# A change to a kernel

A Trainium2 kernel in Tile for eight cores. Each change is traced through the code before it is run; then its result is given, and at the end why.

## The inputs

From the reference program:

~~~python
D_MODEL = 1024
BATCH = 1
SEQ = 512
DEPTH = 2
DEC_BATCH = 1
DEC_SEQ = 256
PAST_LEN = 128
GRID_W = 64
HEAD_DIM = 64
ROPE_THETA = 10000.0
NORM_EPS = 1e-6
Q_BLOCK = 128
A_Q_HEADS = 4
A_KV_HEADS = 2
CONV_CH = 256
CONV_WIDTH = 31
C_Q_HEADS = 4
C_KV_HEADS = 2
WINDOW = 128
GLA_HEADS = 4
GLA_DK = 64
GLA_DV = 64
GLA_RANK = 16
GLA_TAU = 16.0
GLA_CHUNK = 64
N_BRANCH = 4
BRANCH_W = 256
N_EXPERTS = 16
EXPERT_FF = 1024
EC_CAPACITY = 2
PLE_DIM = 256
A_COLS = (A_Q_HEADS + 2 * A_KV_HEADS) * HEAD_DIM
B_COLS = 2 * CONV_CH
C_COLS = (C_Q_HEADS + 2 * C_KV_HEADS) * HEAD_DIM
D_COLS = GLA_HEADS * (2 * GLA_DK + 2 * GLA_DV) + 2 * GLA_RANK
G_COLS = N_BRANCH * D_MODEL
IN_COLS = A_COLS + B_COLS + C_COLS + D_COLS + G_COLS
kernel_name = 'hybrid_parallel_encoder_ec_moe'
F32 = jnp.float32
~~~

The reference program's inputs, by name, type and shape, before any split over the cores:

~~~text
x_prompt: bfloat16 [1, 512, 1024]
x_sample: bfloat16 [1, 256, 1024]
p_prompt: bfloat16 [2, 1, 512, 256]
p_sample: bfloat16 [2, 1, 256, 256]
norm_mix: bfloat16 [2, 1024]
w_in: bfloat16 [2, 1024, 6688]
qk_norm: bfloat16 [2, 2, 64]
sink_logit: bfloat16 [2, 4]
conv_dw: bfloat16 [2, 31, 256]
conv_dw_b: bfloat16 [2, 256]
conv_ln_g: bfloat16 [2, 256]
conv_ln_b: bfloat16 [2, 256]
gla_w2: bfloat16 [2, 2, 16, 256]
gla_b2: bfloat16 [2, 2, 256]
gla_norm: bfloat16 [2, 64]
w_branch: bfloat16 [2, 4, 256, 1024]
w_out: bfloat16 [2, 1024, 1024]
norm_ffn: bfloat16 [2, 1024]
w_router: bfloat16 [2, 1024, 16]
w_gate_e: bfloat16 [2, 16, 1024, 1024]
w_up_e: bfloat16 [2, 16, 1024, 1024]
w_down_e: bfloat16 [2, 16, 1024, 1024]
norm_ple: bfloat16 [2, 1024]
w_ple_gate: bfloat16 [2, 1024, 1024]
w_ple_proj: bfloat16 [2, 256, 1024]
norm_final: bfloat16 [1024]
~~~

## The kernel

This version passes the check below. Parts that the changes do not touch are left out, as marked.

~~~python
import numpy as np
import ml_dtypes
import concourse.bass as bass
import concourse.tile as tile
from concourse import mybir
F32 = mybir.dt.float32
BF = mybir.dt.bfloat16
AF = mybir.ActivationFunctionType
ALU = mybir.AluOpType
AX = mybir.AxisListType
ADD, MUL, SUB, MAX, MIN = ALU.add, ALU.mult, ALU.subtract, ALU.max, ALU.min
PSUM = bass.MemoryType.PSUM
GROUPS = [list(range(8))]
SOFTPLUS = 'softplus_and_others'
NEG = -1.0e30
SHARD8 = ("core_a", "core_b", "hbm")
def input_shard_spec():
    return {
        "x_prompt": (None, SHARD8, None),
        "x_sample": (None, SHARD8, None),
        "p_prompt": (None, None, SHARD8, None),
        "p_sample": (None, None, SHARD8, None),
        "w_gate_e": (None, SHARD8, None, None),
        "w_up_e": (None, SHARD8, None, None),
        "w_down_e": (None, SHARD8, None, None),
    }
def _tables():
    t = {}
    f = np.float32
    blk = np.zeros((128, 128), f)
    blk[:64, :64] = 1.0 / 64
    blk[64:, 64:] = 1.0 / 64
    def cs(pos, dim):
        inv = f(10000.0) ** (-np.arange(0, dim, 2, dtype=f) / f(dim))
        ang = pos.astype(f)[:, None] * inv[None, :].astype(f)
        return np.cos(ang).astype(f), np.sin(ang).astype(f)
    cosk = np.zeros((2, 128, 768), f)
    sink = np.zeros((2, 128, 768), f)
    rot = np.zeros((2, 128, 128), f)
    col = 0
    for S in (512, 256):
        tt = np.arange(S)
        rc, rs = cs(tt // 64, 32)
        cc, c_s = cs(tt % 64, 32)
# ... lines 45 to 55 left out
    for b in (0, 64):
        for d in range(64):
            if d % 32 < 16:
                rot[0, b + d + 16, b + d] = -1.0
            else:
                rot[0, b + d - 16, b + d] = 1.0
            if d < 32:
                rot[1, b + d + 32, b + d] = -1.0
            else:
                rot[1, b + d - 32, b + d] = 1.0
    mask = np.zeros((2, 128, 896), f)
    mask[1] = np.where(np.abs(np.arange(896)[None, :] - 384 - np.arange(128)[:, None]) <= 128, 0, NEG)
    j = np.arange(128)[:, None]
    i = np.arange(128)[None, :]
    same = (j // 64) == (i // 64)
    maskg = np.stack([(same & (j <= i)), (same & (j >= i))]).astype(f)
    t["iota"] = np.repeat(np.arange(64, dtype=f)[None, :], 128, 0)
    lane = np.arange(128)[:, None]
    tie = np.full((128, 832), 1.1754944e-38, f)
    tie[:, :560][np.arange(560)[None, :] - 48 < 64 * (lane // 16) + lane % 16] = 0.0
    tie[:, 560:][np.arange(272)[None, :] - 16 < 32 * (lane // 16) + lane % 16] = 0.0
    t["tie"] = tie
    pk = np.zeros((8, 128, 624), f)
    for r in range(8):
        a, dirf = float(r % 2 == 0), float(r % 2 == 0)
        sc = pk[r, :, 0:16]
        sc[:, 0] = a
        sc[:, 1] = 1 - a
        sc[:, 2] = -NEG * a
        sc[:, 3] = dirf
        sc[:, 4] = 1 - dirf
        sc[:, 5] = 2 * dirf - 1
        sc[:64, 6] = -1.0 / 16
        sc[64:, 6] = 1.0 / 16
# ... lines 90 to 93 left out
        sc[:, 11] = -0.5 * a
        sc[:, 12] = sc[:, 7] - sc[:, 4]
        sc[0:16, 10] = dirf
        sc[16:32, 10] = 1 - dirf
        pk[r, :, 16:144] = rot[r % 2]
        pk[r, :, 144:272] = maskg[r % 2]
        pk[r, :, 272:400] = blk
        pk[r, :, 400:528] = 1.0 / 256
        for e in range(2):
            for q in range(3):
                pk[r, :, 528 + e * 48 + q * 16 + 2 * r + e] = 1.0
    t["pk"] = pk
    sl = np.zeros((8, 48, 256), f)
    for r in range(8):
        for q in range(3):
            for e in range(2):
                sl[r, q * 16 + 2 * r + e, e * 128:(e + 1) * 128] = 1.0
    t["sel"] = sl.astype(ml_dtypes.bfloat16)
    t["cs"] = np.concatenate([cosk, sink], axis=2)
    t["mask"] = mask.astype(ml_dtypes.bfloat16)
    t["id0"] = np.concatenate([np.eye(128, dtype=f), np.full((128, 128), 1.0 / 1024, f)], axis=1)
    t["idb"] = np.eye(128, dtype=f).astype(ml_dtypes.bfloat16)
    return t
def kernel(tc, ins, outs):
    nc = tc.nc
    V, SC, PE, GP, SY = nc.vector, nc.scalar, nc.tensor, nc.gpsimd, nc.sync
    tb = {k: nc.inline_tensor(v, name="tb_" + k) for k, v in _tables().items()}
    pid = SY.partition_id()
    kind = pid % 2
    head = pid // 2
    pidv = V.partition_id()
    from contextlib import ExitStack
    with ExitStack() as es:
        cst = es.enter_context(tc.tile_pool(name="cst", bufs=1))
        st = es.enter_context(tc.tile_pool(name="st", bufs=1))
        wk = es.enter_context(tc.tile_pool(name="wk", bufs=1))
        wp = es.enter_context(tc.tile_pool(name="wp", bufs=7))
        bg = es.enter_context(tc.tile_pool(name="bg", bufs=1))
        ps = es.enter_context(tc.tile_pool(name="ps", bufs=1, space=PSUM))
        uid = [0]
        def T(pool, shape, dt, tag, bufs=None):
            uid[0] += 1
            return pool.tile(shape, dt, name=f"{tag}_{uid[0]}", tag=tag, **({} if bufs is None else {"bufs": bufs}))
        def PA(dt=F32, n=512):
            return T(ps, [128, n], dt, "pa", 2)
        def PB(dt=F32, n=512):
            return T(ps, [128, n], dt, "pb", 1)
        def PG(dt=F32, n=512):
            return T(ps, [128, n], dt, "pg", 1)
        def P2():
            return T(ps, [128, 1024], F32, "p2", 2)
        cur = [None]
        def MX(shape, dt, tag, bufs=None):
            return T(cur[0], shape, dt, tag, bufs)
        def BG(shape, dt, tag, offset):
            uid[0] += 1
            return bg.tile(shape, dt, name=f"{tag}_{uid[0]}", tag=tag, offset=offset)
        def t768(p=128):
            return MX([p, 768], F32, "t768", 7)
        def n768(bufs=3):
            return T(wk, [128, 768], F32, "n768", 3)
        def kb(a, n=96):
            return a.unsqueeze(2).to_broadcast([a.shape[0], a.shape[1], n])
        def mb(a, k=8):
            return a.unsqueeze(1).to_broadcast([a.shape[0], k, a.shape[1]])
        def wtile():
            return T(wp, [128, 4096], BF, "w", 7)
        flight = []
        def chain(d):
            flight.append(d.ins)
            if len(flight) > 4:
                tc.add_manual_dep(d.ins, flight[-5].name, mybir.DependencyInfo(
                    mybir.DependencyClass.Sync, mybir.DependencyReason.DATA), reason="weight loads in flight")
        def wload(src, k, eng=None):
            w = wtile()
            c = src.shape[1]
            v = w[:, 0:k * c].rearrange("p (k c) -> p k c", k=k)
            sv = src.rearrange("(k p) c -> p k c", p=128)
            h = k // 4 if k * c > 2048 else k
            for o in range(0, k, h):
                chain(SY.dma_start(out=v[:, o:o + h], in_=sv[:, o:o + h]))
            return v
        def wload_head(l, first=None):
            w_in = ins["w_in"][l]
            z = T(wk, [128, 8, 32], BF, "wz", 1)
            c = (first or []) + [wload(w_in[:, a:a + 512], 8) for a in ((1536, 2048) if first else (0, 1024, 1536, 2048))]
            SY.dma_start(out=z[:], in_=w_in[:, 2560:2592].rearrange("(k p) c -> p k c", p=128))
            c.append(wload(w_in[:, 512:1024], 8))
            return c, z
# ... lines 183 to 185 left out
        def cload(name, shape, src, dt=F32, eng=None):
            x = cst.tile(shape, dt, name="c_" + name)
            (eng or SY).dma_start(out=x[:], in_=src)
            return x
        SC.preload_act_table_set("natural_log_exp_and_others")
        identb = cload("identb", [128, 128], tb["idb"][:, :], BF, SC)
        vr0 = st.tile([16, 128], BF, name="vr0")
        SC.dma_start(out=vr0[:], in_=ins["norm_mix"].rearrange("l (k p) -> (l k) p", p=128))
        id0 = cload("id0", [128, 256], tb["id0"][:, :], F32, SC)
        ident, o1024 = id0[:, 0:128], id0[:, 128:256]
        vr1 = st.tile([58, 128], BF, name="vr1")
        vr2 = st.tile([124, 128], BF, name="vr2")
        row = {}
        nrow = [0]
        def vec(key, src, n, per):
            GP.dma_start(out=vr1[nrow[0]:nrow[0] + n, :], in_=src)
            for l in range(2):
                row[(key, l)] = nrow[0] + l * per
            nrow[0] += n
# ... lines 205 to 225 left out
        heads = {0: wload_head(0, hw0)}
        x = st.tile([128, 8, 96], F32, name="x")
        vcol0 = st.tile([128, 16], F32, name="vcol0")
# ... lines 229 to 234 left out
        vcol = st.tile([128, 58], F32, name="vcol")
        wcv = st.tile([128, 124], F32, name="wcv")
        def col(key, l, k=0, n=1):
            if key == "mix":
                return vcol0[:, l * 8 + k:l * 8 + k + n]
            return vcol[:, row[(key, l)] + k:row[(key, l)] + k + n]
        def rsqrt_two(*jobs, p=128):
# ... lines 242 to 251 left out
            for c, k in ((-0.703952253, 0.703952253 * 2.38924456), (-0.5, 1.5)):
# ... lines 253 to 256 left out
                for (y, src, n), (v, a) in zip(jobs, va):
                    V.scalar_tensor_tensor(y, a, k, y, ADD, MUL)
        def rsqrt_into(y, src, p, n):
            rsqrt_two((y, src, n), p=p)
        class Norm:
            def __init__(self, gkey, l, passes):
                self.key, self.l, self.passes = gkey, l, passes
                self.sq, self.xg = n768(), n768()
                self.HT = T(wk, [128, 2, 8, 96], BF, "HT", 2) if passes else None
            def part(self, k0, n):
                ks, fs = slice(k0, k0 + n), slice(k0 * 96, (k0 + n) * 96)
                xv = x[:, ks].rearrange("p k t -> p (k t)")
                g = self.xg[:, fs]
                SC.activation(self.sq[:, fs], xv, AF.Square)
                V.tensor_mul(g.rearrange("p (k t) -> p k t", k=n), x[:, ks], kb(col(self.key, self.l, k0, n)))
                if self.passes:
                    hi = self.HT[:, 0, ks].rearrange("p k t -> p (k t)")
                    SC.copy(hi, g)
                    if self.passes == 2:
                        V.tensor_sub(self.HT[:, 1, ks].rearrange("p k t -> p (k t)"), g, hi)
        def rows_part(pm, sq, k0, n):
            for k in range(k0, k0 + n):
                PE.matmul(pm[:, 0:96], o1024, sq[:, k * 96:(k + 1) * 96], start=(k == 0), stop=(k == 7))
        def rows_done(pm):
            rs = T(wk, [128, 96], F32, "rs", 2)
            rsqrt_into(rs[:], pm[:, 0:96], 128, 96)
            return rs
        def col_part(pm, sq, k0, n):
            for k in range(k0, k0 + n):
                PE.matmul(pm[0:96, 0:1], sq[:, k * 96:(k + 1) * 96], o1024[:, 0:1], start=(k == 0), stop=(k == 7))
        def col_done(pm):
            rs = T(wk, [96, 1], F32, "rc", 2)
            rsqrt_into(rs[:], pm[0:96, 0:1], 96, 1)
            return rs
        def accum4(p, w, hT, passes, ks):
            for m in range(4):
                for k in ks:
                    for a in range(passes):
                        PE.matmul(p[:, m * 96:(m + 1) * 96], w[:, k, m * 128:(m + 1) * 128], hT[:, a, k, :],
                                  start=(m + k + a == 0), stop=(m == 3 and k == 7 and a == passes - 1))
        def allgather(out, in_, pattern, sizes=None):
            with tc.collective(replica_groups=GROUPS, shared_outs=[out], sems=1) as cc:
                (s,) = cc.sems
                inc = cc.remote_dma_broadcast_einops(out, in_, remote_sem=s, repeat=pattern, sizes=sizes)
                cc.wait_inc(s, inc, acquire=[out])
        def exchange(sends):
            with tc.collective(replica_groups=GROUPS, shared_outs=[o for o, _, _ in sends], sems=len(sends)) as cc:
                for s, (out, in_, kw) in zip(cc.sems, sends):
                    inc = cc.remote_dma_broadcast_einops(out, in_, remote_sem=s, **kw)
                    cc.wait_inc(s, inc, acquire=[out])
        def alltoall(out, in_, pattern):
            with tc.collective(replica_groups=GROUPS, shared_outs=[out], sems=1) as cc:
                (s,) = cc.sems
                inc = cc.remote_dma_broadcast_einops(out, in_, remote_sem=s, rearrange=pattern)
                cc.wait_inc(s, inc, acquire=[out])
        def own(pt, w, c, hT, passes=2):
            for i in range(8 * passes):
                k, a = i // passes, i % passes
                PE.matmul(pt, w[:, k, c], hT[:, a, k, :], start=(i == 0), stop=(i == 8 * passes - 1))
        def bank(p, m):
            o = (m // 4) * 512 + (m % 4) * 96
            return p[:, o:o + 96]
        def table(after, name):
            with tc.issue_after(after.ins):
                return SC.preload_act_table_set(name)
        def half2(p2):
            return p2[:].rearrange("p (b c) -> p b c", b=2)[:, :, 0:384]
        def v2(a):
            return a.rearrange("p (b c) -> p b c", b=2)
        def fill(p):
            return p[:, 0:384].rearrange("p (m t) -> p m t", t=96)
        def seqs(ap, p0, p1):
            return ((ap[p0:p1, 0:512].rearrange("p (s t) -> p s t", t=64), slice(0, 64)),
                    (ap[p0:p1, 512:768].rearrange("p (s t) -> p s t", t=32), slice(64, 96)))
        eps = cst.tile([128, 1], F32, name="eps")
        GP.memset(eps[:], 1e-6)
        EG = st.tile([128, 10, 120], F32, name="EG")
        GP.memset(EG[:, 0, :], 0.0)
        GP.memset(EG[:, 9, :], 0.0)
        rst = cst.tile([128, 768], F32, name="rst")
        GP.memset(rst[:], 1.0)
        GP.memset(rst[:].rearrange("p (c t) -> p c t", t=64)[:, :, 0:1], 0.0)
        N0 = Norm("mix", 0, 2)
        pm = PB()
        for c in range(2):
            N0.part(c * 4, 4)
            rows_part(pm, N0.sq, c * 4, 4)
        front = {0: (N0.HT, rows_done(pm), None)}
        DG = {}
        def diagonals(l, steps):
            if l not in DG:
                DG[l] = T(st, [128, 31, 128], BF, "DG", 1)
            for j0 in steps:
                n = min(8, 31 - j0)
                taps = wcv[:, l * 62 + 1:l * 62 + 62:2][:, j0:j0 + n]
                GP.tensor_mul(DG[l][:, j0:j0 + n, :], mb(identb[:], n), kb(taps, 128))
        w2, nsink, gq, wr_, pT = [], [], [], [], []
        late = {}
        def small_operands():
            pp = PG(BF, 1024)
            PE.transpose(pp[:, 0:58], vr1[:], identb[0:58, 0:58])
            PE.transpose(pp[:, 64:188], vr2[:], identb[0:124, 0:124])
            V.tensor_copy(vcol[:], pp[:, 0:58])
            V.tensor_scalar(wcv[:], pp[:, 64:188], 0.5, None, MUL)
            diagonals(0, range(0, 31, 8))
            for l in range(2):
                b = st.tile([128, 1], F32, name=f"gq{l}")
                V.tensor_scalar(b[:], col("qkn", l), scal[:, 0:1], scal[:, 1:2], MUL, ADD)
                gq.append(b)
            nb2 = late["nb2"] = st.tile([128, 2], F32, name="nb2")
            V.tensor_scalar(nb2[:], vcol[:, 56:58], -1.0, None, MUL)
            cs = cload("cs", [128, 1536], tb["cs"][bass.ds(kind, 1)].rearrange("o p c -> (o p) c"))
            late["cos"], late["sin"] = cs[:, 0:768], cs[:, 768:1536]
            late["w2"], late["sk"] = [], []
            for l in range(2):
                a = st.tile([32, 128], BF, name=f"w2b{l}")
                for h_ in range(2):
                    for d in range(2):
                        SY.dma_start(out=a[d * 16:(d + 1) * 16, h_ * 64:(h_ + 1) * 64],
                                     in_=ins["gla_w2"][l, d, :, bass.ds(head * 64, 64)])
                late["w2"].append(a)
                a = st.tile([128, 1], BF, name=f"sinkb{l}")
                SY.dma_start(out=a[:], in_=ins["sink_logit"][l:l + 1, bass.ds(head, 1)].to_broadcast([128, 1]))
                late["sk"].append(a)
            late["maskt"] = cload("mask", [128, 896], tb["mask"][bass.ds(kind, 1)].rearrange("o p c -> (o p) c"), BF)
            late["sel"] = cload("sel", [48, 256], tb["sel"][bass.ds(pid, 1)].rearrange("o p c -> (o p) c"), BF)
            late["iota"] = cload("iota", [128, 64], tb["iota"][:, :], F32, GP)
            for l in range(2):
                b = st.tile([128, 8, 16], BF, name=f"wr{l}")
                GP.dma_start(out=b[:], in_=ins["w_router"][l].rearrange("(k p) e -> p k e", p=128))
                wr_.append(b)
                a = st.tile([96, 256], BF, name=f"pb{l}")
                GP.dma_start(out=a[0:64, :], in_=ins["p_prompt"][l, 0])
                GP.dma_start(out=a[64:96, :], in_=ins["p_sample"][l, 0])
                pT.append(a)
        def small_late():
            for l in range(2):
                b = st.tile([32, 128], F32, name=f"w2f{l}")
                V.tensor_scalar(b[:], late["w2"][l][:], scal[0:32, 10:11], None, MUL)
                w2.append(b)
                b = st.tile([128, 1], F32, name=f"sinkf{l}")
                V.tensor_scalar(b[:], late["sk"][l][:], scal[:, 9:10], scal[:, 2:3], MUL, ADD)
                nsink.append(b)
        for l in range(2):
            full = l == 0
            npass = 2 if full else 1
            w_in = ins["w_in"][l]
            with tc.tile_pool(name="mx%d" % l, bufs=1, reuse_waits="tile") as cur[0], tc.manual_schedule(
                    engines={mybir.EngineType.PE, mybir.EngineType.DVE, mybir.EngineType.Activation}):
                HT, rs_, fp = front[l]
                hw, wz = heads[l]
                SB1 = BG([128, 8, 2, 96], F32, "SB1", 0)
                SB2 = BG([128, 8, 2, 96], F32, "SB2", 6144)
                R1 = BG([128, 8, 2, 96], F32, "R1", 12288)
                R2 = BG([128, 8, 2, 96], F32, "R2", 18432)
                GP.memset(SB1[64:128, :, 1, :], 0.0)
                GP.memset(SB2[32:64, :, 1, :], 0.0)
                B1 = SB1[:].rearrange("p (t h k) s c -> p t h k s c", t=2, h=2)
                B2 = SB2[:].rearrange("p (t h k) s c -> p t h k s c", t=2, h=2)
                def evac(dst, src, p0, n):
                    r = rs_[p0:p0 + n, :]
                    for d in src.shape[1:-1]:
                        r = r.unsqueeze(1)
                    V.tensor_mul(dst, src, r.to_broadcast(list(src.shape)))
                def flat(p, m):
                    return p[:, 0:m * 96].rearrange("p (m t) -> p m t", t=96)
                def two(a):
                    return mb(a, 2)
                for kd in range(2):
                    if fp:
                        p = fp[kd]
                    else:
                        p = PA()
                        accum4(p, hw[kd], HT, 2, range(8))
                    f = fill(p)
                    for hh in range(2):
                        evac(B1[0:64, :, hh, kd, 0, :], f[hh * 64:(hh + 1) * 64, 0:2, :], hh * 64, 64)
# ... lines 434 to 436 left out
                RD = MX([64, 8, 96], F32, "rd", 1)
                RA = MX([128, 8, 96], BF, "ra", 1)
# ... lines 439 to 441 left out
                def post(i, out, in_, acquire, **kw):
                    inc = cc.remote_dma_broadcast_einops(out, in_, remote_sem=cc.sems[i], **kw)
                    cc.wait_inc(cc.sems[i], inc, acquire=[acquire])
# ... lines 445 to 471 left out
                VT = BG([128, 6, 128], F32, "VT", 27136)
# ... lines 473 to 489 left out
                def rope():
                    V.tensor_add(xc[:], xc[:], rs2[:])
                    qT, kT = t768(), t768(64)
                    V.tensor_mul(qT[:], xc[:], rs[:])
                    return qT, kT
# ... lines 495 to 504 left out
                SR = MX([128, 192], F32, "sr", 1)
# ... lines 506 to 512 left out
                TT = MX([128, 32, 96], F32, "tt", 1)
# ... lines 514 to 556 left out
                GA = MX([128, 8, 96], BF, "ga", 1)
                def dims(t):
                    return (512, 0, 4, 384 - t * 128) if t < 4 else (256, 512, 2, 384 - (t - 4) * 128)
                sps, sms = {}, {}
                def scores(t):
                    n, off, kt_n, mo = dims(t)
                    s = sps[t] = PA()
                    PE.matmul(s[:, 0:n], identb[:], maskt[:, mo:mo + n], start=True, stop=False)
                    PE.matmul(s[:, 0:n], qT[0:64, t * 128:(t + 1) * 128], kT[:, off:off + n], start=False, stop=True)
                def softmax(t):
                    n = dims(t)[0]
                    s = sps.pop(t)
                    mx = MX([128, 4], F32, "smx", 6)
                    V.tensor_reduce(mx[:, 0:1], s[:, 0:n], AX.X, MAX)
                    V.tensor_scalar(mx[:, 0:1], mx[:, 0:1], -0.125, nsink[l][:], MUL, MIN)
                    Pm = MX([128, 512], F32, "Pm", 2)
                    SC.activation(Pm[:, 0:n], s[:, 0:n], AF.Exp, bias=mx[:, 0:1], scale=0.125, accum_out=mx[:, 1:2])
                    SC.activation(mx[:, 2:3], nsink[l][:], AF.Exp, bias=mx[:, 0:1], scale=-1.0)
                    sms[t] = Pm, mx
                dgs = {}
                def scales(t):
                    mx = sms[t][1]
                    V.tensor_add(mx[:, 1:2], mx[:, 1:2], mx[:, 2:3])
                    V.reciprocal(mx[:, 3:4], mx[:, 1:2])
                    dg = dgs[t] = MX([128, 128], F32, "dg", 2)
                    V.tensor_scalar(dg[:], ident, mx[:, 3:4], None, MUL)
                def weights(t):
                    n, off, kt_n, mo = dims(t)
                    Pm, dg = sms.pop(t)[0], dgs.pop(t)
                    tp = PB()
                    for k in range(kt_n):
                        PE.matmul(tp[:, k * 128:(k + 1) * 128], Pm[:, k * 128:(k + 1) * 128], dg[:], start=True, stop=True)
                    dst = PT0[:, :, t * 128:(t + 1) * 128] if t < 4 else PT1[:, :, (t - 4) * 128:(t - 3) * 128]
                    SC.copy(dst, tp[:, 0:n].rearrange("p (k q) -> p k q", q=128))
# ... lines 591 to 594 left out
                B = t768()
# ... lines 596 to 623 left out
                ZW = MX([128, 2, 3, 62], F32, "zw", 1)
                EB = MX([128, 2, 4, 15], F32, "eb", 1)
# ... lines 626 to 639 left out
                KH = BG([128, 6, 64], F32, "KH", 25600)
                AT = BG([128, 6, 128], F32, "AT", 10240)
                KV = BG([64, 12, 64], F32, "KV", 13312)
                PRV = BG([64, 2, 12, 64], F32, "PRV", 19456)
# ... lines 644 to 669 left out
                RB = MX([128, 2, 96], F32, "rb", 1)
# ... lines 671 to 691 left out
                def vector(n):
                    for _ in range(n):
                        next(work, None)
# ... lines 695 to 705 left out
                ZH = MX([128, 2, 3, 62], BF, "zh", 1)
# ... lines 707 to 735 left out
                GD = MX([64, 8, 96], F32, "t768", 7)
# ... lines 737 to 774 left out
                for k in range(2):
                    V.tensor_scalar(RB[:, k, :], RB[:, k, :], col("lng", l, k), col("lnb", l, k), MUL, ADD)
                tb_ = MX([128, 2, 96], F32, "sqb", 2)
                SC.activation(tb_[:], RB[:], AF.Tanh, scale=0.5)
                V.tensor_mul(odf, odf, SR[:])
                OD = MX([128, 2, 2, 96], BF, "odb", 1)
                V.tensor_scalar(OD[:, 0], od[:], 0.5, None, MUL)
                V.scalar_tensor_tensor(OD[:, 1], od[:], 0.5, OD[:, 0], MUL, SUB)
                V.scalar_tensor_tensor(RB[:], tb_[:], 1.0, RB[:], ADD, MUL)
                OB = MX([128, 2, 2, 96], BF, "ob", 1)
                V.tensor_scalar(OB[:, 0], RB[:], 0.5, None, MUL)
                V.scalar_tensor_tensor(OB[:, 1], RB[:], 0.5, OB[:, 0], MUL, SUB)
                wb = ins["w_branch"][l]
                M = T(wk, [128, 768], F32, "M", 1)
                def dupload(i):
                    w = wtile()
                    v = w[:].rearrange("p (j c) -> p j c", j=4)
                    for b in range(2):
                        chain(SY.dma_start(out=v[b * 64:(b + 1) * 64], in_=wb[i].rearrange("(j p) c -> p j c", p=64)))
                    return v
                def branch(i, w, rhs, order):
                    for c in range(2):
                        sl = slice(c * 384, (c + 1) * 384)
                        p = PA()
                        for m in range(4):
                            for n, (wj, r) in enumerate(rhs):
                                PE.matmul(p[:, m * 96:(m + 1) * 96], w[:, wj, (c * 4 + m) * 128:(c * 4 + m + 1) * 128], r, start=(n == 0), stop=(n == 3))
                        tv = TT[:, i * 8 + c * 4:i * 8 + c * 4 + 4, :].rearrange("p m t -> p (m t)")
                        SC.activation(tv, tv, AF.Tanh, scale=0.5)
                        if order == 0:
                            V.scalar_tensor_tensor(M[:, sl], tv, 1.0, p[:, 0:384], ADD, MUL)
                        else:
                            tmp = MX([128, 384], F32, "tmp", 2)
                            V.scalar_tensor_tensor(tmp[:], tv, 1.0, p[:, 0:384], ADD, MUL)
                            V.tensor_add(M[:, sl], M[:, sl], tmp[:])
                wA, wB = dupload(0), wload(wb[1], 2)
                gates(3)
                branch(0, wA, [(j, RA[:, 2 * j, :]) for j in range(4)], 0)
                wC = dupload(2)
                gates(4)
                branch(1, wB, [(i // 2, OB[:, i % 2, i // 2, :]) for i in range(4)], 1)
                wD = wload(wb[3], 2)
                gates(32)
                branch(2, wC, [(j, RA[:, 2 * j + 1, :]) for j in range(4)], 1)
                branch(3, wD, [(i // 2, OD[:, i % 2, i // 2, :]) for i in range(4)], 2)
            wo = [wload(ins["w_out"][l][:, c * 512:(c + 1) * 512], 8) for c in range(2)]
            xf = x[:].rearrange("p k t -> p (k t)")
            with tc.tile_pool(name="me%d" % l, bufs=1, reuse_waits="tile") as cur[0], \
                    tc.manual_schedule(engines={mybir.EngineType.PE, mybir.EngineType.DVE, mybir.EngineType.Activation, mybir.EngineType.Pool}):
                tie = MX([128, 832], F32, "tie", 1)
                GP.dma_start(out=tie[:], in_=tb["tie"][:, :])
                MT = T(wk, [128, 2, 8, 96], BF, "HT", 2)
                pw = (PA(), PA())
                for c in range(2):
                    g = M[:, c * 384:(c + 1) * 384]
                    hi = MT[:, 0, c * 4:c * 4 + 4].rearrange("p k t -> p (k t)")
                    SC.copy(hi, g)
                    V.tensor_sub(MT[:, 1, c * 4:c * 4 + 4].rearrange("p k t -> p (k t)"), g, hi)
                for h in range(2):
                    for c in range(2):
                        accum4(pw[c], wo[c], MT, 2, range(h * 4, h * 4 + 4))
                N = Norm("ffn", l, 2)
                pm, pr, pt = PB(), PG(), P2()
                for c in range(2):
                    xv = xf[:, c * 384:(c + 1) * 384]
                    V.scalar_tensor_tensor(xv, pw[c][:, 0:384], 0.5, xv, MUL, ADD)
                    N.part(c * 4, 4)
                    for k in range(c * 4, c * 4 + 4):
                        for a in range(2):
                            PE.matmul(pr[0:96, 0:16], N.HT[:, a, k, :], wr_[l][:, k, :], start=(k + a == 0), stop=(k == 7 and a == 1))
                    col_part(pm, N.sq, c * 4, 4)
                    for k in range(c * 4, c * 4 + 4):
                        PE.transpose(pt[0:96, k * 128:(k + 1) * 128], N.xg[:, k * 96:(k + 1) * 96], ident)
                aff = MX([96, 16], F32, "aff", 1)
                am = MX([96, 4], F32, "am", 1)
                V.tensor_reduce(am[:, 0:1], pr[0:96, 0:16], AX.X, MAX)
                rc = col_done(pm)
                V.tensor_scalar(am[:, 0:1], am[:, 0:1], rc[:], -1.0, MUL, MUL)
                SC.activation(aff[:], pr[0:96, 0:16], AF.Exp, bias=am[:, 0:1], scale=rc[:], accum_out=am[:, 1:2])
                HO = MX([96, 2, 1024], BF, "ho", 1)
                SC.activation(HO[:, 0, :], pt[0:96, :], AF.Copy, scale=rc[:])
                V.reciprocal(am[:, 2:3], am[:, 1:2])
                V.tensor_scalar(aff[:], aff[:], am[:, 2:3], None, MUL)
# ... lines 858 to 862 left out
                V.tensor_copy(a3[:, 2], aff[:])
                pa = PB(BF, 1024)
                PE.transpose(pa[0:48, 0:96], a3[:].rearrange("p q e -> p (q e)"), identb[0:96, 0:96])
                affT = MX([48, 96], BF, "affT", 1)
                V.tensor_copy(affT[:], pa[0:48, 0:96])
                if npass == 2:
                    V.scalar_tensor_tensor(HO[:, 1, :], pt[0:96, :], rc[:], HO[:, 0, :], MUL, SUB)
                AFT = MX([48, 8, 96], BF, "AFT", 1)
                A3G = MX([128, 6, 48], BF, "A3G", 1)
                HS = [BG([128, 6, 1024], BF, "HS%d%d" % (l, a), a * 12288) for a in range(npass)]
                pat, sz = "R (c i) f -> S (R i) c f", {"i": 16}
                exchange([(AFT[:], affT[:], dict(repeat="R p f -> S p R f")),
                          (A3G[:], a3[:].rearrange("p q e -> p (q e)"), dict(repeat=pat, sizes=sz))]
                         + [(HS[a][:], HO[:, a, :], dict(repeat=pat, sizes=sz)) for a in range(npass)])
                rp, rq = (PA(), PA()), P2()
                for e in range(2):
                    PE.matmul(rp[e][:], sel[:, e * 128:(e + 1) * 128], AFT[:, :, 0:64], start=True, stop=True)
                for e in range(2):
                    PE.matmul(rq[:, e * 256:(e + 1) * 256], sel[:, e * 128:(e + 1) * 128], AFT[:, :, 64:96], start=True, stop=True)
                ac = MX([128, 6, 2], F32, "ac", 1)
                A3v = A3G[:].rearrange("p c (q e) -> p c q e", q=3)
                own_e = bass.ds(pidv * 2, 2)
                V.tensor_add(ac[:], A3v[:, :, 0, own_e], A3v[:, :, 1, own_e])
                V.tensor_add(ac[:], ac[:], A3v[:, :, 2, own_e])
                rank = MX([128, 6, 2], F32, "rank", 1)
                PM = [MX([128, 2, 64 if c < 4 else 32], BF, "pm%d" % c, 1) for c in range(6)]
                for c in range(6):
                    for e in range(2):
                        jk = MX([128, 512], BF, "jk", 2)
                        src, n, o = (rp[e][:], 512, 48 - 16 * c) if c < 4 else (rq[:, e * 256:(e + 1) * 256], 256, 560 + 16 - 16 * (c - 4))
                        V.scalar_tensor_tensor(jk[:, 0:n], src, ac[:, c, e:e + 1], tie[:, o:o + n],
                                               SUB, ALU.is_ge, accum_out=rank[:, c, e:e + 1])
                        GP.tensor_scalar(PM[c][:, e, :], iota[:, 0:64 if c < 4 else 32], rank[:, c, e:e + 1], None, ALU.is_equal)
                PMf = [PM[c][:].rearrange("p e k -> p (e k)") for c in range(6)]
                XE = MX([128, npass, 8, 2, 96], BF, "xe", 1)
                for a in range(npass):
                    p01 = P2()
                    dst = [p01[:, 0:384], p01[:, 512:896], PA()[:, 0:384], PB()[:, 0:384]]
                    for cs_ in (range(0, 4), range(4, 6)):
                        for k in range(8):
                            v = dst[k // 2][:, (k % 2) * 192:(k % 2 + 1) * 192].rearrange("p (e s) -> p e s", e=2)
                            for c in cs_:
                                PE.matmul(v[:, :, 0:64] if c < 4 else v[:, :, 64:96], HS[a][:, c, k * 128:(k + 1) * 128], PM[c][:],
                                          start=(c in (0, 4)), stop=(c in (3, 5)))
                    for k2 in range(4):
                        (SC.copy if k2 % 2 == 0 else V.tensor_copy)(XE[:, a, k2 * 2:k2 * 2 + 2].rearrange("p k e s -> p (k e s)"), dst[k2])
                gc = MX([96, 2], F32, "gc", 1)
                PTP = MX([128, 8, 64], BF, "ptp", 1)
                PTS = MX([64, 8, 32], BF, "pts", 1)
                def selection():
                    pgc = PG()
                    for e in range(2):
                        for c in range(6):
# ... lines 916 to 919 left out
                    V.tensor_mul(gs[:], pgc[0:96, 0:96].rearrange("p (e c) -> p e c", e=2), selb[0:96])
                    V.tensor_reduce(gc[:], gs[:], AX.X, ADD)
                    V.tensor_scalar(gc[:], gc[:], 0.5, None, MUL)
                    pt = PB(BF, 1024)
                    for c in range(6):
                        PE.transpose(pt[0:128 if c < 4 else 64, c * 128:(c + 1) * 128], PMf[c], identb[:])
                    SC.copy(PTP[:].rearrange("p r (c i) -> p c r i", c=4), pt[:, 0:512].rearrange("p (c r i) -> p c r i", c=4, r=8))
                    SC.copy(PTS[:].rearrange("p r (c i) -> p c r i", c=2), pt[0:64, 512:768].rearrange("p (c r i) -> p c r i", c=2, r=8))
                HBe = [MX([128, 2, 8, 96], BF, "hb", 2) for e in range(2)]
                def expert(e, c):
                    HB = HBe[e]
                    wg = wload(ins["w_gate_e"][l, e][:, c * 512:(c + 1) * 512], 8)
                    wu = wload(ins["w_up_e"][l, e][:, c * 512:(c + 1) * 512], 8)
                    p = P2()
                    for o, w in ((0, wg), (512, wu)):
                        for m in range(4):
                            n = 8 * npass
                            for i in range(n):
                                a, k = i // 8, i % 8
                                PE.matmul(p[:, o + m * 96:o + (m + 1) * 96], w[:, k, m * 128:(m + 1) * 128],
                                          XE[:, a, k, e, :], start=(i == 0), stop=(i == n - 1))
                    th = MX([128, 384], F32, "th", 2)
                    SC.activation(th[:], p[:, 0:384], AF.Tanh, scale=0.5)
                    V.scalar_tensor_tensor(th[:], th[:], 1.0, p[:, 0:384], ADD, MUL)
                    V.tensor_mul(th[:], th[:], p[:, 512:896])
                    hi = HB[:, 0, c * 4:(c + 1) * 4, :].rearrange("p m t -> p (m t)")
                    SC.copy(hi, th[:])
# ... lines 947 to 958 left out
                Y = {}
                PD = F32 if full else BF
                RP = [MX([128, 8, 192], PD, "rp", 3) if q < 3 else BG([128, 8, 192], PD, "RPB%d" % l, 18432) for q in range(4)]
                PART = [BG([128, 8, 2, 96], PD, "PART%d%d" % (l, q), (q % 3) * 6144) for q in range(4)]
                def down(q):
                    YP = MX([128, 2, 256], BF, "yp", 2)
                    YS = MX([64, 2, 256], BF, "ys", 2)
# ... lines 966 to 986 left out
                def scatter(q):
                    YP, YS = Y.pop(q)
# ... lines 989 to 999 left out
                PP = T(wk, [128, 768], F32, "M", 1)
                def ple_input():
                    pTt = MX([128, 2, 96], BF, "ptt", 1)
                    pp = PB(BF, 1024)
                    for k in range(2):
                        PE.transpose(pp[:, k * 96:(k + 1) * 96], pT[l][:, k * 128:(k + 1) * 128], identb[0:96, 0:96])
                    SC.copy(pTt[:].rearrange("p k t -> p (k t)"), pp[:, 0:192])
                    w = wload(ins["w_ple_proj"][l], 2)
                    for c in range(2):
                        p = PB()
                        for m in range(4):
                            for k in range(2):
                                PE.matmul(p[:, m * 96:(m + 1) * 96], w[:, k, (c * 4 + m) * 128:(c * 4 + m + 1) * 128], pTt[:, k, :], start=(k == 0), stop=(k == 1))
                        SC.activation(PP[:, c * 384:(c + 1) * 384], p[:, 0:384], AF.Copy, scale=0.5)
                pws = {}
                def total(q):
                    xq_ = xf[:, q * 192:(q + 1) * 192]
                    if full:
                        n = 192 if q < 3 else 96
                        if q == 3:
                            p = PB()
                            for i in range(8):
                                PE.matmul(p[:, 0:96], ident, RP[q][:, i, 96:192], start=(i == 0), stop=(i == 7))
                        sm = MX([128, 192], F32, "sm", 1)
                        V.tensor_reduce(sm[:, 0:n], RP[q][:, :, 0:n].rearrange("p s f -> p f s"), AX.X, ADD)
                        V.tensor_add(xq_[:, 0:n], xq_[:, 0:n], sm[:, 0:n])
                        if q == 3:
                            V.tensor_add(xq_[:, 96:192], xq_[:, 96:192], p[:, 0:96])
                    else:
                        p = PB()
                        for i in range(8):
                            PE.matmul(p[:, 0:192], identb[:], RP[q][:, i, :], start=(i == 0), stop=(i == 7))
                        V.tensor_add(xq_, xq_, p[:, 0:192])
                    N.part(q * 2, 2)
                def ple(q):
                    if q == 0:
                        pws["w"] = [wload(ins["w_ple_gate"][l][:, c * 512:(c + 1) * 512], 8) for c in range(2)]
                        pws["p"] = (PA(), PA())
                        pws["m"] = PG()
                    rows_part(pws["m"], N.sq, q * 2, 2)
                    for c in range(2):
                        accum4(pws["p"][c], pws["w"][c], N.HT, npass, range(q * 2, q * 2 + 2))
                with tc.collective(replica_groups=GROUPS, shared_outs=[r[:] for r in RP], sems=4) as cc:
                    def send(q):
                        inc = cc.remote_dma_broadcast_einops(RP[q][:], PART[q][:].rearrange("p s k t -> p s (k t)"),
                                                             remote_sem=cc.sems[q], rearrange="R p S f -> S p R f")
                        cc.wait_inc(cc.sems[q], inc, acquire=[RP[q][:]])
# ... lines 1047 to 1050 left out
                    scatter(1)
                    N = Norm("ple", l, npass)
                    if full:
                        total(0)
                    down(3)
                    scatter(2)
                    if not full:
                        total(0)
                    scatter(3)
                ple(0)
                ple_input()
                total(1)
                ple(1)
                total(2)
                if full:
                    total(3)
                    ple(2)
                else:
                    ple(2)
                    total(3)
                ple(3)
                if l == 0:
                    heads[1] = wload_head(1)
                    N = Norm("mix", 1, 2)
                else:
                    N = Norm("fin", 0, 0)
                rs_ = rows_done(pws["m"])
                pm = PB()
                fp = []
                ths = [MX([128, 384], F32, "th", 2) for c in range(2)]
                hs = [slice(c * 384, (c + 1) * 384) for c in range(2)]
                for c in range(2):
                    V.tensor_mul(ths[c][:].rearrange("p (m t) -> p m t", t=96), fill(pws["p"][c]), mb(rs_[:], 4))
                    SC.activation(ths[c][:], ths[c][:], AF.Tanh, scale=0.5)
                for c in range(2):
                    V.scalar_tensor_tensor(ths[c][:], ths[c][:], 1.0, PP[:, hs[c]], ADD, MUL)
                    V.tensor_add(xf[:, hs[c]], xf[:, hs[c]], ths[c][:])
                    N.part(c * 4, 4)
                if l == 0:
                    SC.preload_act_table_set("natural_log_exp_and_others")
                    fp = [P2(), P2()]
                    w = heads[1][0]
                    accum4(fp[0], w[0], N.HT, 2, range(0, 4))
                    rows_part(pm, N.sq, 0, 8)
                    accum4(fp[1], w[1], N.HT, 2, range(0, 4))
                    accum4(fp[0], w[0], N.HT, 2, range(4, 8))
                    accum4(fp[1], w[1], N.HT, 2, range(4, 8))
                    front[1] = (N.HT, rows_done(pm), fp)
                else:
                    fp = [PA(), PA()]
                    for c in range(2):
                        col_part(pm, N.sq, c * 4, 4)
                        for k in range(4):
                            PE.transpose(fp[c][0:96, k * 128:(k + 1) * 128], N.xg[:, (c * 4 + k) * 96:(c * 4 + k + 1) * 96], ident)
                    rc = col_done(pm)
                    yo = MX([96, 2, 512], BF, "yo", 1)
                    YO = [BG([96, 8, 512], BF, "YO%d" % c, c * 8192) for c in range(2)]
                    SC.activation(yo[:, 0], fp[0][0:96, :], AF.Copy, scale=rc[:])
                    V.tensor_scalar(yo[:, 1], fp[1][0:96, :], rc[:], None, MUL)
                    exchange([(YO[c][:], yo[:, c], dict(repeat="R p f -> S p R f")) for c in range(2)])
                    for c in range(2):
                        cs_ = slice(c * 512, (c + 1) * 512)
                        SY.dma_start(out=outs[0][0].rearrange("(r p) d -> p r d", p=64)[:, :, cs_], in_=YO[c][0:64])
                        SC.dma_start(out=outs[1][0].rearrange("(r p) d -> p r d", p=32)[:, :, cs_], in_=YO[c][64:96])
~~~

## The check

Each version is built for the chip and then run in the instruction-level simulator with its race detector on. The run must end, and the outputs must be finite and agree with the reference within bounds. A version can fail by a data race, a semaphore race, a deadlock, NaN or inf, wrong values, a read of memory that it has not written, or a refusal by the build. The simulator fills memory that was never written with NaN and refuses most reads of bytes that still belong to an earlier tile. Tile gives a tile its slot at its first write; tiles of one tag take their slots in the order in which the code first writes them, while other ready work may be reordered; a deadlock over slots is found when the kernel is built.

## Change 1, to the kernel above

~~~diff
--- before.py
+++ after.py
@@ -69,12 +69,14 @@
     i = np.arange(128)[None, :]
     same = (j // 64) == (i // 64)
     maskg = np.stack([(same & (j <= i)), (same & (j >= i))]).astype(f)
-    t["iota"] = np.repeat(np.arange(64, dtype=f)[None, :], 128, 0)
+    k = np.arange(64, dtype=f)
+    t["iota"] = np.repeat(np.concatenate([k, 512 - 2 * k, 256 - 2 * k])[None, :], 128, 0)
     lane = np.arange(128)[:, None]
-    tie = np.full((128, 832), 1.1754944e-38, f)
-    tie[:, :560][np.arange(560)[None, :] - 48 < 64 * (lane // 16) + lane % 16] = 0.0
-    tie[:, 560:][np.arange(272)[None, :] - 16 < 32 * (lane // 16) + lane % 16] = 0.0
-    t["tie"] = tie
+    m = 1.1754944e-38
+    tie = np.full((128, 832), m, f)
+    tie[:, :560][np.arange(560)[None, :] - 48 < 64 * (lane // 16) + lane % 16] = -m
+    tie[:, 560:][np.arange(272)[None, :] - 16 < 32 * (lane // 16) + lane % 16] = -m
+    t["tie"] = tie.astype(ml_dtypes.bfloat16)
     pk = np.zeros((8, 128, 624), f)
     for r in range(8):
         a, dirf = float(r % 2 == 0), float(r % 2 == 0)
@@ -103,11 +105,12 @@
             for q in range(3):
                 pk[r, :, 528 + e * 48 + q * 16 + 2 * r + e] = 1.0
     t["pk"] = pk
-    sl = np.zeros((8, 48, 256), f)
+    sl = np.zeros((8, 48, 768), f)
     for r in range(8):
         for q in range(3):
-            for e in range(2):
-                sl[r, q * 16 + 2 * r + e, e * 128:(e + 1) * 128] = 1.0
+            sl[r, q * 16 + 2 * r, 0:128] = 1.0
+            sl[r, q * 16 + 2 * r + 1, 128:256] = -1.0
+            sl[r, q * 16 + 2 * r + 1, 256:768] = 1.0
     t["sel"] = sl.astype(ml_dtypes.bfloat16)
     t["cs"] = np.concatenate([cosk, sink], axis=2)
     t["mask"] = mask.astype(ml_dtypes.bfloat16)
@@ -379,8 +382,8 @@
                 SY.dma_start(out=a[:], in_=ins["sink_logit"][l:l + 1, bass.ds(head, 1)].to_broadcast([128, 1]))
                 late["sk"].append(a)
             late["maskt"] = cload("mask", [128, 896], tb["mask"][bass.ds(kind, 1)].rearrange("o p c -> (o p) c"), BF)
-            late["sel"] = cload("sel", [48, 256], tb["sel"][bass.ds(pid, 1)].rearrange("o p c -> (o p) c"), BF)
-            late["iota"] = cload("iota", [128, 64], tb["iota"][:, :], F32, GP)
+            late["sel"] = cload("sel", [48, 768], tb["sel"][bass.ds(pid, 1)].rearrange("o p c -> (o p) c"), BF)
+            late["iota"] = cload("iota", [128, 192], tb["iota"][:, :], F32, GP)
             for l in range(2):
                 b = st.tile([128, 8, 16], BF, name=f"wr{l}")
                 GP.dma_start(out=b[:], in_=ins["w_router"][l].rearrange("(k p) e -> p k e", p=128))
@@ -821,7 +824,7 @@
             xf = x[:].rearrange("p k t -> p (k t)")
             with tc.tile_pool(name="me%d" % l, bufs=1, reuse_waits="tile") as cur[0], \
                     tc.manual_schedule(engines={mybir.EngineType.PE, mybir.EngineType.DVE, mybir.EngineType.Activation, mybir.EngineType.Pool}):
-                tie = MX([128, 832], F32, "tie", 1)
+                tie = MX([128, 832], BF, "tie", 1)
                 GP.dma_start(out=tie[:], in_=tb["tie"][:, :])
                 MT = T(wk, [128, 2, 8, 96], BF, "HT", 2)
                 pw = (PA(), PA())
@@ -839,10 +842,10 @@
                     xv = xf[:, c * 384:(c + 1) * 384]
                     V.scalar_tensor_tensor(xv, pw[c][:, 0:384], 0.5, xv, MUL, ADD)
                     N.part(c * 4, 4)
+                    col_part(pm, N.sq, c * 4, 4)
                     for k in range(c * 4, c * 4 + 4):
                         for a in range(2):
                             PE.matmul(pr[0:96, 0:16], N.HT[:, a, k, :], wr_[l][:, k, :], start=(k + a == 0), stop=(k == 7 and a == 1))
-                    col_part(pm, N.sq, c * 4, 4)
                     for k in range(c * 4, c * 4 + 4):
                         PE.transpose(pt[0:96, k * 128:(k + 1) * 128], N.xg[:, k * 96:(k + 1) * 96], ident)
                 aff = MX([96, 16], F32, "aff", 1)
@@ -874,25 +877,37 @@
                 exchange([(AFT[:], affT[:], dict(repeat="R p f -> S p R f")),
                           (A3G[:], a3[:].rearrange("p q e -> p (q e)"), dict(repeat=pat, sizes=sz))]
                          + [(HS[a][:], HO[:, a, :], dict(repeat=pat, sizes=sz)) for a in range(npass)])
-                rp, rq = (PA(), PA()), P2()
-                for e in range(2):
-                    PE.matmul(rp[e][:], sel[:, e * 128:(e + 1) * 128], AFT[:, :, 0:64], start=True, stop=True)
-                for e in range(2):
-                    PE.matmul(rq[:, e * 256:(e + 1) * 256], sel[:, e * 128:(e + 1) * 128], AFT[:, :, 64:96], start=True, stop=True)
-                ac = MX([128, 6, 2], F32, "ac", 1)
+                rp, rq = PA(), PA()
+                PE.matmul(rp[:], sel[:, 0:128], AFT[:, :, 0:64], start=True, stop=True)
+                ac = MX([128, 6, 1], F32, "ac", 1)
                 A3v = A3G[:].rearrange("p c (q e) -> p c q e", q=3)
-                own_e = bass.ds(pidv * 2, 2)
+                own_e = bass.ds(pidv * 2, 1)
                 V.tensor_add(ac[:], A3v[:, :, 0, own_e], A3v[:, :, 1, own_e])
                 V.tensor_add(ac[:], ac[:], A3v[:, :, 2, own_e])
                 rank = MX([128, 6, 2], F32, "rank", 1)
                 PM = [MX([128, 2, 64 if c < 4 else 32], BF, "pm%d" % c, 1) for c in range(6)]
+                def tile_of(c):
+                    return (slice(0, 64), 512, 48 - 16 * c, 64) if c < 4 else (slice(64, 96), 256, 576 - 16 * (c - 4), 32)
+                def one_hot_dve(c):
+                    k = tile_of(c)[3]
+                    V.tensor_scalar(PM[c][:, 0, :], iota[:, 0:k], rank[:, c, 0:1], None, ALU.is_equal)
                 for c in range(6):
-                    for e in range(2):
-                        jk = MX([128, 512], BF, "jk", 2)
-                        src, n, o = (rp[e][:], 512, 48 - 16 * c) if c < 4 else (rq[:, e * 256:(e + 1) * 256], 256, 560 + 16 - 16 * (c - 4))
-                        V.scalar_tensor_tensor(jk[:, 0:n], src, ac[:, c, e:e + 1], tie[:, o:o + n],
-                                               SUB, ALU.is_ge, accum_out=rank[:, c, e:e + 1])
-                        GP.tensor_scalar(PM[c][:, e, :], iota[:, 0:64 if c < 4 else 32], rank[:, c, e:e + 1], None, ALU.is_equal)
+                    tok, n, o, k = tile_of(c)
+                    pe_ = (PB, PG)[c % 2]()
+                    PE.matmul(pe_[:, 0:n], sel[:, 128:256], AFT[:, :, tok], start=True, stop=False)
+                    PE.matmul(pe_[:, 0:n], AFT[:, :, tok.start + (c % 4) * 16:tok.start + (c % 4) * 16 + 16], sel[:, 256:256 + n], start=False, stop=False)
+                    PE.matmul(pe_[:, 0:n], identb[:], tie[:, o:o + n], start=False, stop=True)
+                    if c == 0:
+                        PE.matmul(rq[:, 0:256], sel[:, 0:128], AFT[:, :, 64:96], start=True, stop=True)
+                    ja = MX([128, 512], BF, "ja", 2)
+                    SC.activation(ja[:, 0:n], pe_[:, 0:n], AF.Sign, accum_out=rank[:, c, 1:2])
+                    GP.tensor_scalar(PM[c][:, 1, :], iota[:, 64:128] if c < 4 else iota[:, 128:160], rank[:, c, 1:2], None, ALU.is_equal)
+                    jk = MX([128, 512], BF, "jk", 2)
+                    V.scalar_tensor_tensor(jk[:, 0:n], (rp if c < 4 else rq)[:, 0:n], ac[:, c, 0:1], tie[:, o:o + n],
+                                           SUB, ALU.is_ge, accum_out=rank[:, c, 0:1])
+                    if c:
+                        one_hot_dve(c - 1)
+                one_hot_dve(5)
                 PMf = [PM[c][:].rearrange("p e k -> p (e k)") for c in range(6)]
                 XE = MX([128, npass, 8, 2, 96], BF, "xe", 1)
                 for a in range(npass):
@@ -1060,14 +1075,15 @@
                 ple(0)
                 ple_input()
                 total(1)
-                ple(1)
-                total(2)
                 if full:
+                    ple(1)
+                    total(2)
                     total(3)
-                    ple(2)
                 else:
-                    ple(2)
+                    total(2)
+                    ple(1)
                     total(3)
+                ple(2)
                 ple(3)
                 if l == 0:
                     heads[1] = wload_head(1)
@@ -1077,24 +1093,29 @@
                 rs_ = rows_done(pws["m"])
                 pm = PB()
                 fp = []
-                ths = [MX([128, 384], F32, "th", 2) for c in range(2)]
-                hs = [slice(c * 384, (c + 1) * 384) for c in range(2)]
-                for c in range(2):
-                    V.tensor_mul(ths[c][:].rearrange("p (m t) -> p m t", t=96), fill(pws["p"][c]), mb(rs_[:], 4))
-                    SC.activation(ths[c][:], ths[c][:], AF.Tanh, scale=0.5)
-                for c in range(2):
-                    V.scalar_tensor_tensor(ths[c][:], ths[c][:], 1.0, PP[:, hs[c]], ADD, MUL)
-                    V.tensor_add(xf[:, hs[c]], xf[:, hs[c]], ths[c][:])
-                    N.part(c * 4, 4)
+                ths = [MX([128, 192], F32, "thq", 4) for q in range(4)]
+                qs = [slice(q * 192, (q + 1) * 192) for q in range(4)]
+                if l == 0:
+                    fp = [P2(), P2()]
+                    w = heads[1][0]
+                def quarter(q):
+                    V.scalar_tensor_tensor(ths[q][:], ths[q][:], 1.0, PP[:, qs[q]], ADD, MUL)
+                    V.tensor_add(xf[:, qs[q]], xf[:, qs[q]], ths[q][:])
+                    N.part(q * 2, 2)
+                    if l == 0:
+                        ks = range(q * 2, q * 2 + 2)
+                        accum4(fp[0], w[0], N.HT, 2, ks)
+                        if q == 3:
+                            rows_part(pm, N.sq, 0, 8)
+                        accum4(fp[1], w[1], N.HT, 2, ks)
+                for q in range(4):
+                    V.tensor_mul(ths[q][:].rearrange("p (m t) -> p m t", t=96),
+                                 fill(pws["p"][q // 2])[:, (q % 2) * 2:(q % 2) * 2 + 2, :], mb(rs_[:], 2))
+                    SC.activation(ths[q][:], ths[q][:], AF.Tanh, scale=0.5)
+                for q in range(4):
+                    quarter(q)
                 if l == 0:
                     SC.preload_act_table_set("natural_log_exp_and_others")
-                    fp = [P2(), P2()]
-                    w = heads[1][0]
-                    accum4(fp[0], w[0], N.HT, 2, range(0, 4))
-                    rows_part(pm, N.sq, 0, 8)
-                    accum4(fp[1], w[1], N.HT, 2, range(0, 4))
-                    accum4(fp[0], w[0], N.HT, 2, range(4, 8))
-                    accum4(fp[1], w[1], N.HT, 2, range(4, 8))
                     front[1] = (N.HT, rows_done(pm), fp)
                 else:
                     fp = [PA(), PA()]
~~~

### Trace

1. The diff in order.
 - `iota` grows from 64 to 192 columns.
 - `tie` takes ±m and becomes bf16.
 - `sel` grows to 768 columns: expert 0 at +1, expert 1 at −1 (128:256) and at +1 (256:768).
 - The loads and the `tie` tile follow these shapes.
 - `col_part` moves ahead of the router matmuls (banks `pb`, `pg`).
 - Ranking: expert 0 stays on DVE from `rp`/`rq` (both `pa`). Expert 1 goes through `pe_` (`pb`/`pg` in turn), a `Sign` with `accum_out`, and a GpSimd compare. Tag `ja` is new and `ac` is [128,6,1].
 - `ple(1)` and `total(2)` change places in layer 1.
 - The layer tail runs in quarters, with new tag `thq` (4 slots) and `fp` taken earlier.

2. Who supplies the new constants? `np.concatenate([k, 512 - 2 * k, 256 - 2 * k])` is 192 wide, and `cload("iota", [128, 192], ...)` matches. Reads are 0:64, 64:128 and 128:160. `sel` is [48,768] on both sides. `tie` is bf16 in DRAM and in SBUF, so its GpSimd DMA does not cast. The constant m is 2^-126, the smallest normal fp32, and bf16 has the same exponent range, so it survives exactly. The lines binding `sel` and `iota` locally are left out, but those names were already in use.

3. Does −m in place of 0 alter expert 0? DVE tests `aff_j − aff_i >= tie`. An equal earlier token gives 0 ≥ −m, true; an equal later token or the token itself gives 0 ≥ m, false. Router weights differ by far more than m when they differ. For c=0, columns 48:560 compare j with 64R+i. For c=5, `o`=560 and n=256 end at 816, inside 832; c=4 ends exactly at 832. The count is unchanged.

4. What does `pe_` hold? The first matmul has K=48: the −1 rows pick expert 2r+1 over three parts, giving −aff_j on all 128 lanes. The second has `AFT[:, :, s:s+16]` as the stationary operand: 8×16 = 128 columns in (R i) order, the order that `"R (c i) f -> S (R i) c f"` gives A3G. The moving operand is ones on the same rows, so lane (R,i) gets +aff of token 16c+i. For c=4 and 5, `(c % 4) * 16` is 0 and 16, so s is 64 and 80. The third adds `tie` through `identb`.
 Widths are 512 for c<4 (8×64) and 256 after, each within one 2 KiB bank.

5. Does the sum cancel exactly for equal tokens? The code splitting `a3` is partly left out. If the parts restore `aff`, partial sums are exact; in any case the same three parts enter both matmuls with opposite sign. Then 0 ± m remains, and m is normal. Nonzero differences dwarf m.
 The sign sum is (n − g) − g = n − 2g, the token itself adding +1. `iota` holds 512−2k and 256−2k, so `is_equal` finds rank k. An fp32 accumulator holds these integers exactly.

6. Are the accumulation bits right? Each `pe_` group has `start=True` only on its first matmul. All three write 128 partitions and the same columns. The `rq` matmul at c=0 falls after that group's end and in another bank. The Trainium skill's PSUM page limits the clearing by a first matmul to its own bank and quadrants, so `rp`, `rq` and `pe_` do not disturb one another.

7. Can slots deadlock? `pe_` runs PB, PG, PB, PG, PB, PG. The old holder of `pb` is `pa`, read by `tensor_copy(affT...)`; that of `pg` is `pr`, read last by Exp. At c=2, PE waits for Sign of c=0, which needs only PE work already issued. `rp` and `rq` take the two `pa` slots left by `pw`, whose last readers are the residual adds.
 Later `PA()` in the XE loop waits for `rp`'s DVE read at c=3. DVE reaches it and then c=5 without needing XE matmuls. `rq` is written at c=0, long before DVE reads it at c=4. The chain runs one way.

8. Races on `rank` and `PM`? ACT writes `rank[:, c, 1:2]` and DVE writes `rank[:, c, 0:1]`. GpSimd fills `PM[c][:, 1, :]`, DVE `PM[c][:, 0, :]`. The bytes are disjoint and Tile orders each reader behind its writer. `one_hot_dve(c - 1)` runs for 0..4 and `one_hot_dve(5)` closes the set. GpSimd reads SBUF only.

9. Is `Sign` legal and its table present? It reads PSUM and writes SBUF. The skill's ScalarE page lists sign among the 1-ULP functions and says a compiler pass puts a load before every activation that needs one; which set contains it is not printed, so a small doubt stays. Exp with `accum_out` into a fresh tile shows that no clearing is needed. `bass.ds(pidv * 2, 1)` gives [128,6,1], matching `ac`.

10. `col_part` earlier reads `N.sq`, written by `N.part` just above, into `pb` while the router group is in `pg`: order alone changes.
 Layer 1 becomes total(1), total(2), ple(1), total(3), ple(2), ple(3). Each `ple(q)` still follows the `N.part` in its `total(q)`. `total` takes `pb` afresh, with its reader directly behind. `pws["p"]` starts at k=0 and stops at k=7 as before.

11. The tail: q=0 reads `fill(pws["p"][0])[:, 0:2, :]`, q=1 columns 2:4, q=3 `p[1]` 2:4. Each is [128,2,96] against `mb(rs_[:], 2)` and 192-wide `ths`. `PP` and `xf` use the same `qs`.
 `accum4(fp[0], ...)` starts only at m=k=a=0; m=1..3 at k=0 find cleared bits and overwrite, and q=1..3 accumulate. The stop falls at m=3, k=7, a=1. `rows_part(pm, N.sq, 0, 8)` runs at q=3, after `N.part(6, 2)`, so all of `sq` exists. In layer 1 the `l == 0` branch is skipped, so the missing HT is never touched.
 HT's two slots go MT, ffn, ple, mix: mix takes ffn's slot, whose router reads are long past. Four `thq` slots serve four tiles.

12. Space: `cst` gains 1.5 KiB. The `me` pool gains 2 KiB (`ja`) and 3 KiB (`thq`), less 1.6 KiB (`tie`). The total cannot be formed, since tiles are left out.

13. No fault followed from the printed lines. The riskiest new access is the strided stationary read of `AFT`, closed by the matching `(R i)` lane order and K=48. Residual doubt rests on the `Sign` table and on space. The forecast is that the version passes.

Verdict before the run: it passes the check (chance of passing: 86 in 100).

### Result

The version was refused by the build.

~~~text
   AssertionError: matmul: the stationary operand (lhsT) lowers to [[768, 48], [96, 8], [1, 16]], which must be a [K, M] pattern with exactly one free dimension (got 3 dims including the partition dim); slice or rearrange lhsT so its free dims merge (the compiler back end: "RHS AP can only have one free dimension")
~~~

## Trying a fix

The message rejects a matmul's stationary operand with pattern [768, 48], [96, 8], [1, 16]: 48 partitions of `AFT`'s 768-element row, then 8 ranks 96 apart, then 16 adjacent tokens. Only the second `pe_` matmul has such an operand, `AFT[:, :, tok.start + (c % 4) * 16:...+ 16]`, added by the change. After 16 tokens the next rank starts 96 elements on, so the two free dimensions cannot merge into one of 128. Step 13 named this strided read but checked only lane order and K. All six values of c share the slip; the other printed stationary operands have one free dimension. A repair can lay each c's 128 values side by side in (R i) order before PE loads them. A copy on this core keeps the exchange, and the moving uses of `AFT`, as they are.

~~~diff
--- before.py
+++ after.py
@@ -880,4 +880,6 @@
                 rp, rq = PA(), PA()
                 PE.matmul(rp[:], sel[:, 0:128], AFT[:, :, 0:64], start=True, stop=True)
+                AFC = MX([48, 6, 128], BF, "th", 2)
+                V.tensor_copy(AFC[:].rearrange("p c (r i) -> p c r i", i=16), AFT[:].rearrange("p r (c i) -> p c r i", i=16))
                 ac = MX([128, 6, 1], F32, "ac", 1)
                 A3v = A3G[:].rearrange("p c (q e) -> p c q e", q=3)
@@ -896,5 +898,5 @@
                     pe_ = (PB, PG)[c % 2]()
                     PE.matmul(pe_[:, 0:n], sel[:, 128:256], AFT[:, :, tok], start=True, stop=False)
-                    PE.matmul(pe_[:, 0:n], AFT[:, :, tok.start + (c % 4) * 16:tok.start + (c % 4) * 16 + 16], sel[:, 256:256 + n], start=False, stop=False)
+                    PE.matmul(pe_[:, 0:n], AFC[:, c, :], sel[:, 256:256 + n], start=False, stop=False)
                     PE.matmul(pe_[:, 0:n], identb[:], tie[:, o:o + n], start=False, stop=True)
                     if c == 0:
~~~

`AFC[:, c, :]` is 48 partitions by 128 adjacent elements, holding token 16c+i of rank R at R*16+i; c=4 and 5 begin at 64 and 80, as before. The copy has three free dimensions, like the `PTP` copy. `AFC` needs 1536 bytes, exactly a `th` slot, so the pool does not grow; the experts' `th` comes later and waits only for ranking matmuls. Doubt remains over `Sign`, total space and faults that the refusal hid. Chance of passing: 80 in 100.

The patched version passed the check.

The run confirms that the build takes `AFC[:, c, :]`, that the copy carries the right tokens and that the `th` slots cause no deadlock; the patched version was not run on a chip. The patch cures the fault for the check and keeps every part of the change. It gives up some independence: `pe_`'s second matmul now waits for a DVE copy of `AFT`, which ACT could make instead.

## Why change 1 failed

The deciding rule is the message's own, for a matmul without `perf_mode=DoubleRow` such as this one: a stationary operand is a [K, M] pattern with exactly one free dimension. Two free dims of more than one element each merge only if the outer step equals the inner count times the inner step. The moving operand is treated differently: `AFT[:, :, tok]` has two unmergeable free dims and stays in the patched version. In the printed lines before the change `AFT` is only ever the moving operand, with `sel` stationary.

On a chip. The build refuses this version, so no program exists and nothing reaches a chip.

The trace in hindsight. Step 4 went wrong. It said the second matmul "has `AFT[:, :, s:s+16]` as the stationary operand: 8×16 = 128 columns in (R i) order". It counted columns and checked their order, but took for granted that a two-level free pattern may be a stationary operand. Step 13 then closed this access with lane order and K=48, neither of which bears on the operand's form.

The shape [48, 8, 96] and the slice were printed, so the steps 96 and 1 could be written down. Of the two operands that a matmul reads, the kernel's printed matmuls have free dims that do not merge only in the moving one, such as `AFT[:, :, 0:64]`; their stationary operands, such as `HS[a][:, c, k * 128:(k + 1) * 128]`, reduce to one free dim.

Step 6's "All three write 128 partitions and the same columns" is right; it concerns the outputs and leaves the form of the operands unchecked.

To carry over. When a change makes a slice or a rearranged view of a multi-dimensional tile the stationary operand of a matmul without `perf_mode=DoubleRow`, write out its step and count per dim: after merging, exactly one free dimension may remain, even where the same pattern is accepted as the moving operand.
